# A change to a kernel

A Trainium2 kernel in Tile for eight cores. Each change is traced through the code before it is run; then its result is given, and at the end why.

## The inputs

From the reference program:

~~~python
D_MODEL = 1024
BATCH = 1
SEQ = 1024
DEPTH = 1
ATTN_HEADS = 8
ATTN_KV_HEADS = 2
ATTN_HEAD_DIM = 64
ATTN_GROUP = ATTN_HEADS // ATTN_KV_HEADS
WINDOW = 128
ATTN_BLOCK = WINDOW
ATTN_Q_WIDTH = ATTN_HEADS * ATTN_HEAD_DIM
ATTN_KV_WIDTH = ATTN_KV_HEADS * ATTN_HEAD_DIM
MLSTM_HEADS = 4
MLSTM_QK_DIM = 64
MLSTM_V_DIM = 128
MLSTM_QK_WIDTH = MLSTM_HEADS * MLSTM_QK_DIM
MLSTM_V_WIDTH = MLSTM_HEADS * MLSTM_V_DIM
MLSTM_CHUNK = 128
CONV_WIDTH = 4
D_FF = -(-(8 * D_MODEL) // (3 * 256)) * 256
NORM_EPS = 1e-6
SPLIT_SIZES = (ATTN_Q_WIDTH, ATTN_KV_WIDTH, ATTN_KV_WIDTH,
               2 * MLSTM_QK_WIDTH, MLSTM_V_WIDTH,
               MLSTM_V_WIDTH, MLSTM_HEADS, MLSTM_HEADS,
               D_MODEL, D_MODEL)
IN_WIDTH = sum(SPLIT_SIZES)
kernel_name = "hybrid_swa_sink_alibi_mlstm_gated_swiglu"
_drawn_inputs = setup_float32
def setup_float32(seed: int = 0) -> dict:
    key = jax.random.key(0)
    ks = jax.random.split(key, 20)
    f32 = jnp.float32
    def nrm(k, shape, scale):
        return jax.random.normal(k, shape, f32) * scale
    return {
        "x": nrm(ks[0], (BATCH, SEQ, D_MODEL), 1.0),
        "norm1_g": 1.0 + nrm(ks[1], (DEPTH, D_MODEL), 0.02),
        "w_in": nrm(ks[2], (DEPTH, D_MODEL, IN_WIDTH), D_MODEL ** -0.5),
        "conv_w": nrm(ks[3], (DEPTH, CONV_WIDTH, 2 * MLSTM_QK_WIDTH), CONV_WIDTH ** -0.5),
        "conv_b": nrm(ks[4], (DEPTH, 2 * MLSTM_QK_WIDTH), 0.01),
        "i_bias": nrm(ks[5], (DEPTH, MLSTM_HEADS), 0.1),
        "f_bias": jnp.linspace(3.0, 6.0, MLSTM_HEADS, dtype=f32)[None, :] + nrm(ks[6], (DEPTH, MLSTM_HEADS), 0.1),
        "mlstm_norm_g": 1.0 + nrm(ks[7], (DEPTH, MLSTM_V_WIDTH), 0.02),
        "attn_sinks": nrm(ks[8], (DEPTH, ATTN_HEADS), 0.5),
        "w_attn_branch": nrm(ks[9], (DEPTH, ATTN_Q_WIDTH, D_MODEL), ATTN_Q_WIDTH ** -0.5),
        "w_mlstm_branch": nrm(ks[10], (DEPTH, MLSTM_V_WIDTH, D_MODEL), MLSTM_V_WIDTH ** -0.5),
        "w_out": nrm(ks[11], (DEPTH, D_MODEL, D_MODEL), D_MODEL ** -0.5),
        "norm2_g": 1.0 + nrm(ks[12], (DEPTH, D_MODEL), 0.02),
        "w_ffn_gate": nrm(ks[13], (DEPTH, D_MODEL, D_FF), D_MODEL ** -0.5),
        "w_ffn_up": nrm(ks[14], (DEPTH, D_MODEL, D_FF), D_MODEL ** -0.5),
        "w_ffn_down": nrm(ks[15], (DEPTH, D_FF, D_MODEL), D_FF ** -0.5),
        "final_norm_g": 1.0 + nrm(ks[16], (D_MODEL,), 0.02),
    }
def setup_float32(seed=0):
    import zlib
    import numpy as np
    out = dict(_drawn_inputs(seed))
    spreads = {}
    factors = {'norm1_g': 3.939,
     'conv_b': 30.729,
     'i_bias': 64.0,
     'mlstm_norm_g': 8.0,
     'attn_sinks': 32.361,
     'norm2_g': 4.062,
     'final_norm_g': 8.167}
    for name, (base, spread) in spreads.items():
        noise = np.random.default_rng([zlib.crc32(name.encode()), seed]).standard_normal(out[name].shape)
        drawn = base * np.exp(spread * noise) if base else spread * noise
        out[name] = __import__('jax').numpy.asarray(drawn.astype(out[name].dtype))
    for name, factor in factors.items():
        out[name] = (out[name] * factor).astype(out[name].dtype)
    return out
def setup_inputs():
    return {k: jnp.asarray(v).astype(jnp.bfloat16) for k, v in setup_float32(0).items()}
~~~

## The kernel

This version passes the check below. Parts that the changes do not touch are left out, as marked.

~~~python
import numpy as np
import ml_dtypes
import concourse.bass as bass
from concourse import mybir
from concourse.libnrt import PhysicalAddress, get_dma_mask_from_physical, logical_to_physical_core_id
BF = mybir.dt.bfloat16
F32 = mybir.dt.float32
ACT = mybir.ActivationFunctionType
OP = mybir.AluOpType
POOL = mybir.EngineType.Pool
GROUPS = [list(range(8))]
EPS = 1e-6
P = 128
def input_shard_spec():
    return {
        "w_ffn_gate": (None, None, "hbm"),
        "w_ffn_up": (None, None, "hbm"),
        "w_ffn_down": (None, None, "hbm"),
    }
def phys_of_rank(arm, r):
    lg = arm.logical - arm.logical % 8 + r
    return logical_to_physical_core_id(lg, arm.node_id_4 & 1, trn_type="TRN2")
def xfer(arm, r, src, dst, sem, mask):
    pa = PhysicalAddress.from_phys(phys_of_rank(arm, r))
    return bass.RemoteDMATransfer(dma_engine_mask=mask, srcs=[src],
                                  dsts=[bass.Dst(dst, rid=pa.rid, pnc=pa.pnc, write_sem=sem.sem)])
# ... lines 27 to 39 left out
NRING = 9
FREE = 2
# ... lines 42 to 64 left out
def kernel(tc, ins, outs):
# ... lines 66 to 69 left out
    V, S, G, PE, SP = nc.vector, nc.scalar, nc.gpsimd, nc.tensor, nc.sync
    I32 = mybir.dt.int32
    ET = mybir.EngineType
    with tc.sbuf_pool(name="sb", bufs=1) as sb, tc.sbuf_pool(name="wr", bufs=NRING) as wr, \
            tc.psum_pool(name="ps", bufs=8) as psp, \
            tc.manual_schedule(engines={ET.PE, ET.DVE, ET.Activation, ET.Pool, ET.SP}):
        SHARE = {"dw": "t0", "prT": "t0", "pr": "t1",
                 "xs": "t13", "X2": "t5", "R2": "t14", "warm4": "warm2", "wT": "t4", "ob": "t4", "xt": "t5", "ds_": "t5", "pr": "t1", "num": "t6", "fR": "t6", "nl": "t7", "xg": "t7", "zm": "t8", "bs": "gR", "uN": "t12", "xr": "t12", "qT": "t13", "osb": "t13", "scw": "t14", "oT": "t14", "jk": "t15", "dgf2": "t15", "mq": "t16", "hT": "t16", "xo": "xo", "dgf": "t17", "dgr": "t17", "sc": "t10", "hf2": "t10", "F2": "t0", "cv": "t11", "hh": "t11", "th": "t9"}
        def T(name, shape, dt=BF):
            return sb.tile(shape, dt, name=name, tag=SHARE.get(name, name))
        def PS(name, dt=F32):
            return psp.tile([P, 512 if dt == F32 else 1024], dt, name=name, tag="ps")
# ... lines 82 to 84 left out
            def gap():
                if fill:
                    fill.pop(0)()
# ... lines 88 to 101 left out
        def after(ins_, dep):
            tc.add_manual_dep(ins_.ins, dep.ins.name, mybir.DependencyInfo(mybir.DependencyClass.Sync, mybir.DependencyReason.DATA), reason="pace")
        X = ins["x"][0]
        W = ins["w_in"][0]
# ... lines 106 to 112 left out
        def piece(out, in_):
            i = SP.dma_start(out=out, in_=in_)
            if len(stream) >= FREE + 2:
                after(i, stream[-depth[0]])
            stream.append(i)
            return i
        def wcols(src, lo, n, nk=8, dyn=None, tag="w"):
            t = wr.tile([P, 4096 if tag == "w" else 2048], BF, name=tag, tag=tag, bufs=NRING if tag == "w" else 5)
            v = t[:, 0:nk * n].rearrange("p (k c) -> p k c", k=nk)
            cs = src[:, lo:lo + n] if dyn is None else src[:, bass.ds(dyn, n)]
            cs = cs.rearrange("(k p) c -> p k c", p=P)
            m = nk // 2 if nk * n > 2048 else nk
            return v, [piece(v[:, i:i + m], cs[:, i:i + m]) for i in range(0, nk, m)]
        def mqk_piece(k, n):
            return piece(w_mqk[:, k:k + n], W[k * P:(k + n) * P, 768:1280].rearrange("(k p) c -> p k c", p=P))
        def wrows(src, lo, nk, dyn=None):
            t = wr.tile([P, 4096], BF, name="w", tag="w", bufs=NRING)
            v = t[:, 0:nk * 1024].rearrange("p (k c) -> p k c", k=nk)
            rs_ = (src[lo:lo + nk * P, :] if dyn is None else src[bass.ds(dyn, nk * P), :]).rearrange("(k p) c -> p k c", p=P)
            return v, [piece(v[:, i:min(i + 2, nk)], rs_[:, i:min(i + 2, nk)]) for i in range(0, nk, 2)]
        w_mqk = wr.tile([P, 4096], BF, name="w", tag="w", bufs=NRING)[:].rearrange("p (k c) -> p k c", k=8)
# ... lines 134 to 150 left out
        other = (pid + 1) % 2
        w_mv = wr.tile([P, 4096], BF, name="w", tag="w", bufs=NRING)[:].rearrange("p (k c) -> p k c", k=8)
# ... lines 153 to 166 left out
        for hx in (half, other):
            w_at.append(wr.tile([P, 2048], BF, name="wh", tag="wh", bufs=5)[:].rearrange("p (k c) -> p k c", k=4))
# ... lines 169 to 204 left out
        with tc.collective(replica_groups=GROUPS, shared_outs=[rU[:], rQ[:], rTo[:], rKV[:], rsc[:], ra[:], ro[:], rTA[:], rTM[:], rF[:], rR[:], rX[:], rH[:]], sems=18) as cc:
            s_u, s_to, s_q, s_kv, s_sc, s_state, s_ta, s_tm, s_f, s_r, s_x, s_h0, s_h1, s_e, s_o, *sl = cc.sems
            loc, sent = [], []
            def settle(lag):
                while len(sent) > lag:
                    slot, n, src = sent.pop(0)
                    if isinstance(n, int):
                        cc.wait_inc(slot, n, acquire_for_writing=[src], block_collective=True)
                        continue
                    for arm in tc.SwitchCoreId([POOL], n=256):
                        if n(arm):
                            cc.wait_inc(slot, n(arm), acquire_for_writing=[src], block_collective=True)
            def begin(n, src):
                settle(2)
                loc.append(sl[len(loc) % 3])
                sent.append((loc[-1], n, src))
            def pair_send(src, dst, sem):
                begin(16, src)
                for arm in tc.SwitchCoreId([POOL], n=256):
                    cc.remote_dma_fused([xfer(arm, arm.logical % 8 ^ 1, src, dst, sem, 0xffff)], local_sem=loc[-1])
                cc.wait_inc(sem, 16, acquire=[dst])
            def all_send(src, dst, sem):
                begin(14, src)
                for arm in tc.SwitchCoreId([POOL], n=256):
                    rk = arm.logical % 8
                    others = [r for r in range(8) if r != rk]
                    ms = split_masks(arm, others)
                    cc.remote_dma_fused([xfer(arm, r, src, dst[:, 7 - rk], sem, ms[r]) for r in others], local_sem=loc[-1])
                cc.wait_inc(sem, 14, acquire=[dst[:]])
            def later_send(src, dst, sem):
                settle(2)
                slot = sl[len(loc) % 3]
                loc.append(slot)
                sent.append((slot, lambda arm: 2 * (7 - arm.logical % 8), src))
                for arm in tc.SwitchCoreId([POOL], n=256):
                    rk = arm.logical % 8
                    ms = split_masks(arm, [r for r in range(8) if r != rk])
                    if rk < 7:
                        cc.remote_dma_fused([xfer(arm, r, src, dst[:, 7 - rk], sem, ms[r]) for r in range(rk + 1, 8)], local_sem=slot)
                    if rk:
                        cc.wait_inc(sem, 2 * rk, acquire=[dst[:]])
            def next_send(src, dst, sem):
                begin(8, src)
                for arm in tc.SwitchCoreId([POOL], n=256):
                    r = (arm.logical % 8 + 1) % 8
                    m = get_dma_mask_from_physical(arm.pa.phys, phys_of_rank(arm, r))
                    bits = [e for e in range(16) if m >> e & 1][:8]
                    assert len(bits) == 8
                    cc.remote_dma_fused([xfer(arm, r, src, dst, sem, sum(1 << e for e in bits))], local_sem=loc[-1])
                cc.wait_inc(sem, 8, acquire=[dst])
# ... lines 255 to 264 left out
            def warm_pe(n, w=512):
                for _ in range(n):
                    PE.matmul(pwarm[:, 0:w], lhsT=wsrc[:, 0:P], rhs=wsrc[:, 0:w], start=True, stop=True)
# ... lines 268 to 277 left out
            def dw_build(E, t):
                for j in range(4):
                    E.tensor_scalar(out=dw[:, 4 * j + t], in0=ident, scalar1=cwc[:, 4 * j + t:4 * j + t + 1], scalar2=None, op0=OP.mult)
            pu = {}
            def x_t(x_, c):
                pu[c] = [PS("pu", BF) for _ in range(2)]
                for k in range(8):
                    PE.transpose(pu[c][k // 4][:, (k % 4) * P:(k % 4 + 1) * P], x_[:, k * P:(k + 1) * P], ident)
            def u_out(a):
                V.tensor_tensor(out=uT[:, 4 * a:4 * a + 4, P:2 * P], in0=pu[1][a][:, 0:512].rearrange("p (q t) -> p q t", q=4),
                                in1=g1[:, 4 * a:4 * a + 4].unsqueeze(2).to_broadcast([P, 4, P]), op=OP.mult)
            y, b_ = T("y", [P, 4], F32), T("b_", [P, 4], F32)
            MAGIC = float(0x5f3759df)
            def chain(E, c, flag, np_=P):
                x1, y1, b1 = ms[0:np_, c:c + 1], y[0:np_, c:c + 1], b_[0:np_, c:c + 1]
                yield E.tensor_scalar(out=x1, in0=ss[0:np_, c:c + 1], scalar1=1.0 / 1024, scalar2=EPS, op0=OP.mult, op1=OP.add)
                yield E.tensor_scalar(out=y1.bitcast(I32), in0=x1.bitcast(I32), scalar1=-0.5, scalar2=MAGIC, op0=OP.mult, op1=OP.add)
                for k in (3.0, 12.0):
                    yield E.tensor_scalar(out=b1, in0=y1, scalar1=y1, scalar2=x1, op0=OP.mult, op1=OP.mult)
                    yield E.tensor_scalar(out=y1, in0=b1, scalar1=k, scalar2=y1, op0=OP.subtract, op1=OP.mult)
                yield E.tensor_scalar(out=rt[:] if c == 3 else rs[:, c:c + 1], in0=y1, scalar1=flag, scalar2=None, op0=OP.mult)
            rt, dgt, dgf = T("rt", [3, 1], F32), T("dgt", [3, 3], F32), T("dgf", [P, P], F32)
            NT = P + 3
# ... lines 301 to 307 left out
            def dw1(E, t, j):
                E.tensor_scalar(out=dw[:, 4 * j + t], in0=ident, scalar1=cwc[:, 4 * j + t:4 * j + t + 1], scalar2=None, op0=OP.mult)
# ... lines 310 to 324 left out
            def dw_act(t, js):
                for j in js:
                    S.activation(out=dw[:, 4 * j + t], in_=ident, func=ACT.Copy, scale=cwc[:, 4 * j + t:4 * j + t + 1])
# ... lines 328 to 331 left out
            def mqk_mm(t, ks):
                for k in ks:
                    PE.matmul(pm[t // 2][:, (t % 2) * NT:(t % 2 + 1) * NT], lhsT=w_mqk[:, k, t * P:(t + 1) * P], rhs=uT[:, k, 125:256],
                              start=k == 0 and t % 2 == 0, stop=k == 7 and t % 2 == 1)
            def mqk_out(a, lo, hi):
                V.tensor_tensor(out=mq[:, 2 * a:2 * a + 2, lo:hi], in0=pm[a][:, 0:2 * NT].rearrange("p (a t) -> p a t", a=2)[:, :, lo:hi],
                                in1=rep[:, 125 + lo:125 + hi].unsqueeze(1).to_broadcast([P, 2, hi - lo]), op=OP.mult)
# ... lines 339 to 367 left out
            def mv_mm(ks):
                for k in ks:
                    PE.matmul(pmv[:], lhsT=uo(k), rhs=w_mv[:, k], start=k == 0, stop=k == 7)
            mv_mm((0,))
            PE.matmul(pr_[:, P:256], lhsT=onesf[:], rhs=dgf[:], start=True, stop=True)
            mv_mm((1,))
            pb = PS("pb")
            for o, l_ in ((0, trib), (4, onesb)):
                for i in range(2):
                    PE.matmul(pb[:, o:o + 4], lhsT=l_[:], rhs=spb[:, i], start=i == 0, stop=i == 1)
            mv_mm((2,))
            PE.matmul(prh[:, 0:3], lhsT=onesf[0:3, :], rhs=dgt[:], start=True, stop=True)
            mv_mm((3,))
            V.tensor_copy(out=rep[:, P:256], in_=pr_[:, P:256])
            mqk_out(1, 3, NT)
            V.tensor_tensor(out=db[:], in0=gif[:, 0:4], in1=pb[:, 0:4], op=OP.add)
            V.tensor_copy(out=rep[:, 125:128], in_=prh[:, 0:3])
            mqk_out(1, 0, 3)
            mqk_out(0, 3, NT)
            mqk_out(0, 0, 3)
            uN = T("uN", [P, 8, P])
            G.tensor_tensor(out=uN[:], in0=uT[:, :, P:2 * P], in1=rep[:, P:2 * P].unsqueeze(1).to_broadcast([P, 8, P]), op=OP.mult)
            pair_send(uN[:], rU[:], s_u)
            def bias_build(E, hs):
                for h in hs:
                    E.tensor_scalar(out=bs[:, h], in0=ad[:], scalar1=tb[:, 24 + h:25 + h], scalar2=None, op0=OP.mult)
            bias_build(G, (4,))
            G.tensor_scalar(out=nsnk[:], in0=snk[:], scalar1=-1.0, scalar2=None, op0=OP.mult)
            pd = PS("pd", BF)
            PE.transpose(pd[0:4, 0:P], db[:], ident)
            pv = PS("pv", BF)
            PE.transpose(pv[:, 0:16], vec[:], ident[0:16, 0:16])
            V.tensor_copy(out=col[:], in_=pv[:, 0:16])
            V.tensor_tensor(out=d[:], in0=gif[:, 0:4], in1=pb[:, 0:4], op=OP.add)
            V.tensor_copy(out=nb[:], in_=pb[:, 0:4])
            V.tensor_scalar(out=sct[:, 4:8], in0=pb[:, 4:8], scalar1=-1.0, scalar2=None, op0=OP.mult)
            V.tensor_tensor_scan(out=cmT[:], data0=pd[0:4, 0:P], data1=onesb[0:4, :], initial=-3.0e38, op0=OP.max, op1=OP.mult)
            V.tensor_scalar(out=col[:, 12:16], in0=col[:, 12:16], scalar1=0.25 * 128 ** 0.5 / 16, scalar2=None, op0=OP.mult)
            V.tensor_scalar(out=hb[:], in0=cbias, scalar1=0.5, scalar2=None, op0=OP.mult)
            V.tensor_tensor(out=dgl[:], in0=ident[0:4, 0:4], in1=cmT[:, P - 1:P].to_broadcast([4, 4]), op=OP.mult)
            cv, th, qk = T("cv", [P, 4, P]), T("th", [P, 4, P]), T("qk", [P, 4, P])
            pcv = [PS("pcv") for _ in range(4)]
            def conv_mm(t):
                for j in range(4):
                    PE.matmul(pcv[t][:, 0:P], lhsT=dw[:, 4 * j + t], rhs=mq[:, t, j:j + P], start=j == 0, stop=j == 3)
            def conv_th(t):
                S.activation(out=th[:, t], in_=pcv[t][:, 0:P], func=ACT.Tanh, scale=0.5, bias=hb[:, t:t + 1])
            def conv_cv(t):
                S.activation(out=cv[:, t], in_=pcv[t][:, 0:P], func=ACT.Identity, bias=cbias[:, t:t + 1])
            def conv_qk(t):
                V.scalar_tensor_tensor(out=qk[:, t:t + 2], in0=th[:, t:t + 2], scalar=1.0, in1=cv[:, t:t + 2], op0=OP.add, op1=OP.mult)
            conv_mm(3)
            conv_mm(2)
            conv_mm(0)
            conv_mm(1)
            pc = PS("pc")
            PE.matmul(pc[:, 0:4], lhsT=cmT[:], rhs=ident[0:4, 0:4], start=True, stop=True)
            PE.matmul(pc[:, 4:8], lhsT=onesb[0:4, :], rhs=dgl[:], start=True, stop=True)
            mv_mm(range(4, 8))
            for t in (2, 3):
                conv_th(t)
                conv_cv(t)
            V.tensor_copy(out=sct[:, 0:4], in_=pc[:, 4:8])
            V.tensor_copy(out=cm[:], in_=pc[:, 0:4])
            V.tensor_tensor(out=dl[:], in0=d[:], in1=sct[:, 0:4], op=OP.subtract)
            S.activation(out=wl[:], in_=dl[:], func=ACT.Exp)
            conv_qk(2)
            all_send(sct[:], rsc, s_sc)
            for t in (0, 1):
                conv_th(t)
                conv_cv(t)
            S.activation(out=va[:, :, 0:P], in_=pmv[:].rearrange("p (h v) -> p h v", h=4), func=ACT.Copy, scale=rs[:, 1:2])
            qT, kv = T("qT", [P, 2, 2, P]), T("kv", [P, 3 * P])
            pkk, pvv, pks = PS("pkk"), PS("pvv"), PS("pks")
            for k in range(8):
                PE.matmul(pkk[:, 0:P], lhsT=w_kv[:, k, 0:P], rhs=uo(k), start=k == 0, stop=k == 7)
            pk = PS("pk", BF)
            for t in range(2):
                PE.transpose(pk[:, t * P:(t + 1) * P], qk[:, 2 + t], ident)
            for k in range(8):
                PE.matmul(pvv[:, 0:P], lhsT=uo(k), rhs=w_kv[:, k, P:256], start=k == 0, stop=k == 7)
            kw = T("kw", [P, 4, 64])
            V.scalar_tensor_tensor(out=kw[:], in0=pk[:, 0:256].rearrange("p (h x) -> p h x", h=4), scalar=1.0 / 32,
                                   in1=wl[:].unsqueeze(2).to_broadcast([P, 4, 64]), op0=OP.mult, op1=OP.mult)
            conv_qk(0)
            V.tensor_tensor(out=kr[:], in0=pkk[:, 0:P], in1=rep[:, P:2 * P], op=OP.mult)
            V.tensor_copy(out=kv[:, bass.ds(half_v * P, P)], in_=kr[:])
            pw = PS("pw")
            PE.matmul(pw[:].rearrange("p (h t) -> p h t", h=4), lhsT=ident, rhs=maskT.unsqueeze(1).to_broadcast([P, 4, P]), start=True, stop=False)
            for h in range(4):
                PE.matmul(pw[:, h * P:(h + 1) * P], lhsT=sel[:, h * P:(h + 1) * P], rhs=cmT[:], start=False, stop=h == 3)
            for i in range(2):
                S.activation(out=kv[:, bass.ds((pa_ + i) % 2 * 64 + 2 * P, 64)], in_=pvv[:, 64 * i:64 * i + 64], func=ACT.Copy, scale=rs[:, 1:2])
            pS = PS("pS")
            for h in range(4):
                PE.matmul(pS[64 * (h % 2):64 * (h % 2) + 64, (h // 2) * 129:(h // 2) * 129 + 129], lhsT=kw[:, h], rhs=va[:, h, 0:129], start=True, stop=True)
            PE.matmul(pks[:, 0:P], lhsT=swp, rhs=kr[:], start=True, stop=True)
            V.tensor_copy(out=kv[:, bass.ds(other_v * P, P)], in_=pks[:, 0:P])
            next_send(kv[:], rKV[:], s_kv)
            V.tensor_copy(out=stS[:], in_=pS[:, 0:258])
            bias_build(V, range(0, 4))
            later_send(stS[:], ra, s_state)
            bias_build(G, (5, 6, 7))
            wT = T("wT", [P, 4, P])
            for h in range(4):
                S.activation(out=wT[:, h], in_=pw[:, h * P:(h + 1) * P], func=ACT.Exp, bias=d[:, h:h + 1])
            psc = [PS("psc") for _ in range(2)]
            for h in range(4):
                o = 64 * (h % 2)
                PE.matmul(psc[h % 2][:, (h // 2) * P:(h // 2 + 1) * P], lhsT=qk[o:o + 64, 2 + h // 2], rhs=qk[o:o + 64, h // 2], start=True, stop=True)
            scw = T("scw", [P, 4, P])
            for c in (1, 0):
                pq = PS("pq")
                for t in range(2):
                    for k in range(8):
                        PE.matmul(pq[:, t * P:(t + 1) * P], lhsT=w_q[:, k, t * P:(t + 1) * P], rhs=(uN, rU)[c][:, k], start=k == 0, stop=k == 7)
                S.activation(out=qT[:, c], in_=pq[:, 0:256].rearrange("p (t x) -> p t x", t=2), func=ACT.Copy, scale=0.125)
                if c:
                    pair_send(qT[:, 1], rQ[:], s_q)
            for a in range(2):
                V.scalar_tensor_tensor(out=scw[:, a::2], in0=psc[a][:, 0:256].rearrange("p (h t) -> p h t", h=2), scalar=1.0 / 32,
                                       in1=wT[:, a::2], op0=OP.mult, op1=OP.mult)
            bl, sh, mj = T("bl", [P, 4, 8], F32), T("sh", [P, 4, 8], F32), T("mj", [P, 4, 8], F32)
            V.tensor_tensor(out=bl[:], in0=rsc[:, :, 4:8].rearrange("p s h -> p h s"), in1=tb[:, 0:8].unsqueeze(1).to_broadcast([P, 4, 8]), op=OP.mult)
            V.tensor_tensor(out=mj[:], in0=rsc[:, :, 0:4].rearrange("p s h -> p h s"), in1=tb[:, 8:16].unsqueeze(1).to_broadcast([P, 4, 8]), op=OP.add)
            V.tensor_tensor_scan(out=sh[:].rearrange("p h s -> p (h s)"), data0=tb[:, 32:64], data1=bl[:].rearrange("p h s -> p (h s)"), initial=0.0, op0=OP.mult, op1=OP.add)
            V.tensor_tensor(out=mj[:], in0=mj[:], in1=sh[:], op=OP.add)
            mp = T("mp", [P, 4], F32)
            V.tensor_reduce(out=mp[:], in_=mj[:], axis=mybir.AxisListType.X, op=OP.max)
            V.tensor_tensor(out=mp[:], in0=mp[:], in1=sh[:, :, 7], op=OP.max)
            V.tensor_tensor(out=mj[:], in0=mj[:], in1=mp[:].unsqueeze(2).to_broadcast([P, 4, 8]), op=OP.subtract)
            wg_ = T("wg_", [P, 4, 8], F32)
            S.activation(out=wg_[:], in_=mj[:], func=ACT.Exp)
            M, ex, exo = T("M", [P, 4], F32), T("ex", [P, 3, 4], F32), T("exo", [P, 3, 4], F32)
            V.tensor_tensor(out=M[:], in0=mp[:], in1=cm[:], op=OP.max)
            V.tensor_tensor(out=ex[:, 0], in0=cm[:], in1=M[:], op=OP.subtract)
            V.tensor_tensor(out=ex[:, 1], in0=mp[:], in1=M[:], op=OP.subtract)
            V.tensor_tensor(out=ex[:, 2], in0=nb[:], in1=M[:], op=OP.subtract)
            S.activation(out=exo[:], in_=ex[:], func=ACT.Exp)
            ws = T("ws", [P, 2, 8], F32)
            V.tensor_copy(out=ws[0:64], in_=wg_[0:64, 0::2])
            V.tensor_copy(out=ws[64:128], in_=wg_[64:128, 1::2])
            dgw = T("dgw", [P, 7, P])
            for j in range(7):
                V.tensor_scalar(out=dgw[:, j], in0=ident, scalar1=ws[:, 1, 1 + j:2 + j], scalar2=None, op0=OP.mult)
            pmo = PS("pmo")
            for c, u in enumerate((uN, rU)):
                for k in range(8):
                    PE.matmul(pmo[:, c * 256:(c + 1) * 256], lhsT=u[:, k], rhs=w_mo[:, k], start=k == 0, stop=k == 7)
            to = T("to", [P, 2, 256])
            S.activation(out=to[:], in_=pmo[:].rearrange("p (c x) -> p c x", c=2), func=ACT.Tanh, scale=0.5)
            pair_send(to[:, 1], rTo[:], s_to)
            nmx, es, den = T("nmx", [P, 8], F32), T("es", [P, 8], F32), T("den", [P, 8], F32)
            pr, sc = T("pr", [P, 8, 256]), T("sc", [P, 8, 256], F32)
            def softmax(hs):
                for h in hs:
                    V.tensor_tensor_reduce(out=sc[:, h], in0=SC(h), in1=bs[:, h], scale=-1.0, scalar=nsnk[:, h:h + 1], op0=OP.add, op1=OP.min, accum_out=nmx[:, h:h + 1])
                    S.activation(out=pr[:, h], in_=sc[:, h], func=ACT.Exp, scale=-1.0, bias=nmx[:, h:h + 1], accum_out=den[:, h:h + 1])
            tgA, tgM = T("tgA", [P, 2, 4, P]), T("tgM", [P, 2, 4, P])
            pgt = {}
            def gate_mm(b, wg, a, ts=(0, 1), cs=(0, 1), ks=range(8)):
                if ts[0] == 0 and cs[0] == 0:
                    pgt[b, a] = PS("pgt")
                for t in ts:
                    for c in cs:
                        u = (uN, rU)[c]
                        for k in ks:
                            PE.matmul(pgt[b, a][:, t * 256 + c * P:t * 256 + (c + 1) * P], lhsT=wg[:, k, (2 * a + t) * P:(2 * a + t + 1) * P], rhs=u[:, k], start=k == 0, stop=k == 7)
            def gate_k(b, wg, a, ks):
                if ks[0] == 0:
                    pgt[b, a] = PS("pgt")
                for t in range(2):
                    for c, u in enumerate((uN, rU)):
                        for k in ks:
                            PE.matmul(pgt[b, a][:, t * 256 + c * P:t * 256 + (c + 1) * P], lhsT=wg[:, k, (2 * a + t) * P:(2 * a + t + 1) * P], rhs=u[:, k],
                                      start=k == 0 and t == 0 and c == 0, stop=k == 7 and t == 1 and c == 1)
            def gate_act(b, a):
                S.activation(out=(tgA, tgM)[b][:, :, 2 * a:2 * a + 2].rearrange("p c t x -> p t c x"), in_=pgt[b, a][:].rearrange("p (t c x) -> p t c x", t=2, c=2), func=ACT.Tanh, scale=0.5)
            sc_ps = {a: PS("asc") for a in (0, 2, 1, 3)}
            SC = lambda h: sc_ps[2 * (h % 2) + h // 4][:, (h // 2 % 2) * 256:(h // 2 % 2 + 1) * 256]
            def scores(hs):
                for h in hs:
                    o, c = 64 * (h % 2), (0 if h % 2 == h // 4 else P)
                    for hf, src in enumerate((rKV, kv)):
                        PE.matmul(SC(h)[:, hf * P:(hf + 1) * P], lhsT=(qT[o:o + 64, 0, h // 2] if h < 4 else rQ[o:o + 64, h // 2 - 2]), rhs=src[o:o + 64, (c if hf else P - c):(c if hf else P - c) + P], start=True, stop=True)
            gate_k(0, w_ga, 0, range(4))
            scores(range(4))
            pn = [PS("pn") for _ in range(2)]
            for h in range(4):
                PE.matmul(pn[h // 2][:, (h % 2) * 129:(h % 2 + 1) * 129], lhsT=scw[:, h], rhs=va[:, h, 0:129], start=True, stop=True)
            nl = T("nl", [P, 4, 129], F32)
            for h in range(4):
                S.activation(out=nl[:, h], in_=pn[h // 2][:, (h % 2) * 129:(h % 2 + 1) * 129], func=ACT.Copy, scale=exo[:, 0, h:h + 1])
            Cb, Ca = T("Cb", [P, 2, 129]), T("Ca", [P, 129], F32)
            def carry(j):
                if j == 0:
                    V.tensor_scalar(out=Ca[:], in0=ra[:, 1, 0:129], scalar1=ws[:, 0, 1:2], scalar2=None, op0=OP.mult)
                else:
                    V.scalar_tensor_tensor(out=Cb[:, 0] if j == 6 else Ca[:], in0=ra[:, 1 + j, 0:129], scalar=ws[:, 0, 1 + j:2 + j], in1=Ca[:], op0=OP.mult, op1=OP.add)
            carry(0)
            for h in range(4):
                carry(h + 1)
                softmax((h,))
            gate_k(0, w_ga, 0, range(4, 8))
            pC = PS("pC")
            for j in range(7):
                PE.matmul(pC[:, 0:129], lhsT=dgw[:, j], rhs=ra[:, 1 + j, 129:258], start=j == 0, stop=j == 6)
            carry(5)
            V.tensor_copy(out=Cb[:, 1], in_=pC[:, 0:129])
            carry(6)
            gate_mm(0, w_ga, 1, (0,))
            gate_act(0, 0)
            scores(range(4, 8))
            pin = [PS("pin") for _ in range(2)]
            for h in range(4):
                o = 64 * (h % 2)
                PE.matmul(pin[h % 2][:, (h // 2) * 129:(h // 2 + 1) * 129], lhsT=qk[o:o + 64, h // 2], rhs=Cb[o:o + 64, h // 2], start=True, stop=True)
            softmax((4,))
            num, ssn, jk = T("num", [P, 4, 129], F32), T("ssn", [P, 4], F32), T("jk", [P, 4, P])
            for h in range(4):
                V.scalar_tensor_tensor(out=num[:, h], in0=pin[h % 2][:, (h // 2) * 129:(h // 2 + 1) * 129], scalar=exo[:, 1, h:h + 1], in1=nl[:, h], op0=OP.mult, op1=OP.add)
                S.activation(out=jk[:, h], in_=num[:, h, 0:P], func=ACT.Square, accum_out=ssn[:, h:h + 1])
            softmax((5, 6, 7))
            gate_mm(0, w_ga, 1, (1,))
            V.tensor_tensor(out=es[:], in0=snk[:], in1=nmx[:], op=OP.add)
            S.activation(out=es[:], in_=es[:], func=ACT.Exp)
            gate_act(0, 1)
            pair_send(tgA[:, 1], rTA[:], s_ta)
            gate_mm(1, w_gm, 0)
            dn, rn0 = T("dn", [P, 4], F32), T("rn0", [P, 4], F32)
            hh, dgr = T("hh", [P, 4, P]), T("dgr", [P, 4, P])
            prT = T("prT", [P, 8, 2, P])
            pp = [PS("pp", BF) for _ in range(2)]
            for a in range(2):
                for q in range(8):
                    h, hf = 4 * a + q // 2, q % 2
                    PE.transpose(pp[a][:, q * P:(q + 1) * P], pr[:, h, hf * P:(hf + 1) * P], ident)
            V.scalar_tensor_tensor(out=dn[:], in0=num[:, :, 128], scalar=-1.0, in1=num[:, :, 128], op0=OP.mult, op1=OP.max)
            V.tensor_tensor(out=dn[:], in0=dn[:], in1=exo[:, 2], op=OP.max)
            def hh_half(i):
                hs = bass.ds((half_v, other_v)[i] * 2, 2)
                V.scalar_tensor_tensor(out=hh[:, hs], in0=(to[:, 0], rTo[:])[i].rearrange("p (h v) -> p h v", h=2), scalar=1.0,
                                       in1=num[:, hs, 0:P], op0=OP.add, op1=OP.mult)
            hh_half(0)
            V.tensor_tensor(out=dn[:], in0=dn[:], in1=dn[:], op=OP.mult)
            hh_half(1)
            V.scalar_tensor_tensor(out=rn0[:], in0=dn[:], scalar=128 * EPS, in1=ssn[:], op0=OP.mult, op1=OP.add)
            rn = rsqrt16("rn", rn0[:], 4, (
                lambda: V.tensor_tensor(out=den[:], in0=den[:], in1=es[:], op=OP.add),
                lambda: V.reciprocal(out=den[:], in_=den[:]),
                lambda: V.tensor_copy(out=prT[:, 4:8], in_=pp[1][:].rearrange("p (h f t) -> p h f t", h=4, f=2))))
            for i in range(2):
                S.copy(out=prT[:, 2 * i:2 * i + 2], in_=pp[0][:, 512 * i:512 * i + 512].rearrange("p (h f t) -> p h f t", h=2, f=2))
            gate_mm(1, w_gm, 1, (0,))
            gate_act(1, 0)
            po = PS("po")
            for h in (0, 1, 4, 5, 6, 7, 2, 3):
                for hf in range(2):
                    PE.matmul(po[:, h * 64:(h + 1) * 64], lhsT=prT[:, h, hf], rhs=(rKV[:, 2 * P + 64 * (1 - h // 4):3 * P - 64 * (h // 4)], kv[:, 2 * P + 64 * (h // 4):2 * P + 64 * (h // 4) + 64])[hf], start=hf == 0, stop=hf == 1)
            for h in range(2):
                V.tensor_scalar(out=dgr[:, h], in0=ident, scalar1=rn[:, h:h + 1], scalar2=None, op0=OP.mult)
                S.activation(out=dgr[:, 2 + h], in_=ident, func=ACT.Copy, scale=rn[:, 2 + h:3 + h])
            osb = T("osb", [P, 512])
            V.tensor_tensor(out=osb[:].rearrange("p (h c) -> p h c", h=8), in0=po[:].rearrange("p (h c) -> p h c", h=8),
                            in1=den[:].unsqueeze(2).to_broadcast([P, 8, 64]), op=OP.mult)
            z, zm = T("z", [P, 8, P]), T("zm", [P, 8, P])
            tgv = ((tgA[:, 0], rTA[:]), (tgM[:, 0], rTM[:]))
            def branch_mm(w, src, hx):
                py = PS("py")
                for t in range(4):
                    for k in range(4):
                        PE.matmul(py[:, t * P:(t + 1) * P], lhsT=w[hx][:, k, t * P:(t + 1) * P], rhs=src[:, k], start=k == 0, stop=k == 3)
                return py
            def branch_out(py, b, hx, dst):
                V.scalar_tensor_tensor(out=dst[:, 4 * hx:4 * hx + 4], in0=tgv[b][hx], scalar=1.0,
                                       in1=py[:].rearrange("p (t c) -> p t c", t=4), op0=OP.add, op1=OP.mult)
            def z_add(hx):
                V.tensor_tensor(out=z[:, 4 * hx:4 * hx + 4], in0=z[:, 4 * hx:4 * hx + 4], in1=zm[:, 4 * hx:4 * hx + 4], op=OP.add)
            poT, phT = PS("poT", BF), [PS("phT") for _ in range(2)]
            oT, hT = T("oT", [P, 4, P]), T("hT", [P, 4, P])
            gate_mm(1, w_gm, 1, (1,), (0,))
            gate_mm(1, w_gm, 1, (1,), (1,), range(4))
            for k in range(4):
                PE.matmul(phT[k // 2][:, (k % 2) * P:(k % 2 + 1) * P], lhsT=hh[:, k], rhs=dgr[:, k], start=True, stop=True)
            for k in range(2):
                S.activation(out=hT[:, k], in_=phT[0][:, k * P:(k + 1) * P], func=ACT.Copy, scale=col[:, 12 + k:13 + k])
                V.tensor_scalar(out=hT[:, 2 + k], in0=phT[1][:, k * P:(k + 1) * P], scalar1=col[:, 14 + k:15 + k], scalar2=None, op0=OP.mult)
            gate_mm(1, w_gm, 1, (1,), (1,), range(4, 8))
            gate_act(1, 1)
            for k in range(4):
                PE.transpose(poT[:, k * P:(k + 1) * P], osb[:, k * P:(k + 1) * P], ident)
            V.tensor_scalar(out=oT[:], in0=poT[:, 0:512].rearrange("p (k t) -> p k t", k=4), scalar1=0.5, scalar2=None, op0=OP.mult)
            pair_send(tgM[:, 1], rTM[:], s_tm)
            warm2 = T("warm2", [P, 1], F32)
            S.activation(out=warm2[:], in_=onesf[:, 0:1], func=ACT.Silu)
            ym0 = branch_mm(w_ml, hT, 0)
            branch_out(ym0, 1, 0, zm)
            ya0 = branch_mm(w_at, oT, 0)
            branch_out(ya0, 0, 0, z)
            z_add(0)
            ya1 = branch_mm(w_at, oT, 1)
            branch_out(ya1, 0, 1, z)
            ym1 = branch_mm(w_ml, hT, 1)
            branch_out(ym1, 1, 1, zm)
            z_add(1)
            px = [PS("px") for _ in range(3)]
            xc = (slice(0, 512), slice(512, 768), slice(768, 1024))
            s2 = T("s2", [P, 2], F32)
            x2b, fR = T("x2b", [P, 1024]), T("fR", [P, 8, P])
            pf = [PS("pf", BF) for _ in range(4)]
            pfk = lambda k: pf[k // 2][:, (k % 2) * P:(k % 2 + 1) * P]
            r0, dgf2 = T("r0", [P, 1], F32), T("dgf2", [P, 2, P])
            def out_mm(a, ks):
                for k in ks:
                    PE.matmul(px[a][:, 0:xc[a].stop - xc[a].start], lhsT=z[:, k], rhs=w_o[k // 4][:, k % 4, xc[a]], start=k == 0, stop=k == 7)
            def x2_out(a, lo=0, hi=None):
                hi = hi or xc[a].stop - xc[a].start
                cs = slice(xc[a].start + lo, xc[a].start + hi)
                V.tensor_tensor(out=x2b[:, cs], in0=px[a][:, lo:hi], in1=xo[:, cs], op=OP.add)
            def x2_t(ks):
                for k in ks:
                    PE.transpose(pfk(k), x2b[:, k * P:(k + 1) * P], ident)
            for a in range(3):
                out_mm(a, range(4))
            out_mm(0, range(4, 8))
            x2_out(0, 0, 256)
            x2_out(0, 256, 512)
            out_mm(1, range(4, 8))
            x2_out(1)
            out_mm(2, (4,))
            x2_t((0, 1))
            out_mm(2, (5, 6))
            x2_t((2, 3))
            out_mm(2, (7,))
            x2_out(2)
            for k in range(4):
                S.activation(out=fR[:, k], in_=pfk(k), func=ACT.Copy, scale=g2[:, k:k + 1])
            x2_t((4, 5))
            S.activation(out=junk[:, 0:512], in_=x2b[:, 0:512], func=ACT.Square, accum_out=s2[:, 0:1])
            S.activation(out=junk[:, 512:1024], in_=x2b[:, 512:1024], func=ACT.Square, accum_out=s2[:, 1:2])
            def fR_out(k):
                V.tensor_tensor(out=fR[:, k:k + 2], in0=pf[k // 2][:, 0:256].rearrange("p (t c) -> p t c", t=2), in1=g2[:, k:k + 2].unsqueeze(2).to_broadcast([P, 2, P]), op=OP.mult)
            widths = (512, 512, 384)
            wg_t, off = [], 0
            for n in widths:
                wg_t.append((wcols(ins["w_ffn_gate"][0], off, n)[0], wcols(ins["w_ffn_up"][0], off, n)[0]))
                depth[0] = 2 + len(wg_t) // 2
                off += n
            wd_t = [wr.tile([P, 4096], BF, name="w", tag="w", bufs=NRING)[:].rearrange("p (k c) -> p k c", k=8) for _ in range(3)]
            wd = lambda ft: wd_t[ft // 8][:, ft % 8]
            for lo in (0, 4, 8, 11, 15, 16, 20):
                n = {0: 4, 4: 4, 8: 3, 11: 4, 15: 1, 16: 4, 20: 2}[lo]
                row = (half if lo < 11 else other) * 1408 + (lo if lo < 11 else lo - 11) * P
                piece(wd_t[lo // 8][:, lo % 8:lo % 8 + n], ins["w_ffn_down"][0][bass.ds(row, n * P), :].rearrange("(k p) c -> p k c", p=P))
            SP.dma_start(out=fgb[:], in_=ins["final_norm_g"].rearrange("(a f) -> a f", a=1)[:, bass.ds(half * 512, 512)].broadcast_to([P, 512]))
            hf2, F2, R2, X2 = T("hf2", [P, 2, 11, P]), T("F2", [P, 2, 8, P]), T("R2", [P, 2, P], F32), T("X2", [P, 2, 512])
            slot = (half_v, other_v)
            rf2 = [T("rf2", [P, P], F32), rR]
            def ffn_mm(p_, w, nt, src):
                for t in range(nt):
                    for k in range(8):
                        PE.matmul(p_[:, t * P:(t + 1) * P], lhsT=w[:, k, t * P:(t + 1) * P], rhs=src[:, k], start=k == 0, stop=k == 7)
            def ffn_rep(r_):
                prp = PS("prp")
                V.tensor_scalar(out=dgf2[:, 0], in0=ident, scalar1=r_, scalar2=None, op0=OP.mult)
                V.scalar_tensor_tensor(out=dgf2[:, 1], in0=ident, scalar=r_, in1=dgf2[:, 0], op0=OP.mult, op1=OP.subtract)
                for i in range(2):
                    PE.matmul(prp[:, 0:P], lhsT=onesb[:], rhs=dgf2[:, i], start=i == 0, stop=i == 1)
                S.activation(out=rf2[0][:], in_=prp[:, 0:P], func=ACT.Copy, scale=1.0 / 16)
            def ffn_act(i, r_, dst, p1, p2):
                n = widths[i]
                nt = n // P
                v3 = lambda t: t[:, 0:n].rearrange("p (t c) -> p t c", t=nt)
                r4 = r_.unsqueeze(1).to_broadcast([P, nt, P])
                gR = sb.tile([P, 512], F32, name="gR", bufs=1)
                sgt, uR = sb.tile([P, 512], BF, name="sgt", bufs=2), sb.tile([P, 512], BF, name="uR", bufs=2)
                V.tensor_tensor(out=v3(gR), in0=v3(p1), in1=r4, op=OP.mult)
                S.activation(out=sgt[:, 0:n], in_=gR[:, 0:n], func=ACT.Silu)
                V.tensor_tensor(out=v3(uR), in0=v3(p2), in1=r4, op=OP.mult)
                V.tensor_tensor(out=dst, in0=v3(uR), in1=v3(sgt), op=OP.mult)
            def hf_first(c):
                return hf2[:].rearrange("p c f t -> p (c f) t")[:, bass.ds(slot[c] * 11, 4)]
            def to_slot(c, f_, r_, x_):
                V.tensor_copy(out=F2[:].rearrange("p c k t -> p (c k) t")[:, bass.ds(slot[c] * 8, 8)], in_=f_)
                V.tensor_copy(out=R2[:].rearrange("p c t -> p (c t)")[:, bass.ds(slot[c] * P, P)], in_=r_)
                V.tensor_copy(out=X2[:].rearrange("p c t -> p (c t)")[:, bass.ds(slot[c] * 512, 512)], in_=x_)
            def ffn_up(i, c):
                p1, p2 = PS("p1"), PS("p2")
                ffn_mm(p1, wg_t[i][0], widths[i] // P, F2[:, c])
                ffn_mm(p2, wg_t[i][1], widths[i] // P, F2[:, c])
                ffn_act(i, R2[:, c], hf2[:, c, 4 * i:4 * i + widths[i] // P], p1, p2)
            p1, p2 = PS("p1"), PS("p2")
            def p1_k(ks, p_=p1, w=wg_t[0][0]):
                for k in ks:
                    for t in range(4):
                        PE.matmul(p_[:, t * P:(t + 1) * P], lhsT=w[:, k, t * P:(t + 1) * P], rhs=fR[:, k], start=k == 0 and t == 0, stop=k == 7 and t == 3)
            p1_k((0, 1))
            fR_out(4)
            x2_t((6, 7))
            fR_out(6)
            pair_send(fR[:], rF[:], s_f)
            p1_k(range(2, 8))
            V.tensor_tensor(out=r0[:], in0=s2[:, 0:1], in1=s2[:, 1:2], op=OP.add)
            V.tensor_scalar(out=r0[:], in0=r0[:], scalar1=1.0 / 1024, scalar2=EPS, op0=OP.mult, op1=OP.add)
            r2 = rsqrt16("r2", r0[:], 1)
            p1_k(range(8), p2, wg_t[0][1])
            ffn_rep(r2[:])
            pair_send(rf2[0][:], rR[:], s_r)
            begin(16, x2b[:])
            for arm in tc.SwitchCoreId([POOL], n=256):
                lo = 512 * (1 - arm.logical % 2)
                cc.remote_dma_fused([xfer(arm, arm.logical % 8 ^ 1, x2b[:, lo:lo + 512], rX[:], s_x, 0xffff)], local_sem=loc[-1])
            cc.wait_inc(s_x, 16, acquire=[rX[:]])
            ffn_act(0, rf2[0][:], hf_first(0), p1, p2)
            to_slot(0, fR[:], rf2[0][:], x2b[:, bass.ds(half_v * 512, 512)])
            p1, p2 = PS("p1"), PS("p2")
            ffn_mm(p1, wg_t[0][0], 4, rF)
            ffn_mm(p2, wg_t[0][1], 4, rF)
            to_slot(1, rF[:], rR[:], rX[:])
            ffn_act(0, rR[:], hf_first(1), p1, p2)
            epsc = T("epsc", [P, 1], F32)
            V.memset(epsc[:], EPS)
            V.memset(ro[:, 0, :, 256:260], 0.0)
            ffn_up(1, 0)
            ffn_up(1, 1)
            ffn_up(2, 0)
            pair_send(hf2[:, 0], rH[:, 0], s_h0)
            ffn_up(2, 1)
            pair_send(hf2[:, 1], rH[:, 1], s_h1)
            settle(0)
            warm4 = T("warm4", [P, 1], F32)
            S.activation(out=warm4[:], in_=onesf[:, 0:1], func=ACT.Sqrt)
            def down(c, p_, lo, n, first=True):
                for ft in range(22):
                    src = (hf2, rH)[ft // 11][:, c, ft % 11]
                    PE.matmul(p_[:, 0:n], lhsT=src, rhs=wd(ft)[:, lo:lo + n], start=first and ft == 0, stop=ft == 21)
            def row_out(c, lo, n, x_, i):
                S.activation(out=junk[:, lo:lo + n], in_=x_, func=ACT.Square, accum_out=ro[:, 0, c, 256 + i:257 + i])
                V.tensor_tensor(out=ro[:, 0, c, lo // 2:(lo + n) // 2].bitcast(BF), in0=x_, in1=fgb[:, lo:lo + n], op=OP.mult)
            def mask0(arm, r):
                return get_dma_mask_from_physical(phys_of_rank(arm, r), phys_of_rank(arm, 0))
            def gather_send(c, sem, lo=0, hi=260):
                loc.append(sl[len(loc) % 3])
                sent.append((loc[-1], lambda arm: arm.logical % 8 and bin(mask0(arm, arm.logical % 8)).count("1"), ro[:, 0, c, lo:hi]))
                for arm in tc.SwitchCoreId([POOL], n=256):
                    rk = arm.logical % 8
                    if rk:
                        cc.remote_dma_fused([xfer(arm, 0, ro[:, 0, c, lo:hi], ro[:, rk, c, lo:hi], sem, mask0(arm, rk))], local_sem=loc[-1])
            r4 = T("r4", [P, 2, 4], F32)
            oo = outs[0][0].rearrange("(q c p) (a n) -> p q c a n", p=128, c=2, a=2)
            def finish(c, sem, parts):
                of = wr.tile([P, 4096], BF, name="w", tag="w", bufs=NRING)[:].rearrange("p (q a f) -> p q a f", q=4, a=2)
                for arm in tc.SwitchCoreId([POOL, ET.DVE, ET.Activation, ET.SP], n=256):
                    if arm.logical % 8:
                        continue
                    n = sum(bin(mask0(arm, r)).count("1") for r in range(1, 8))
                    cc.wait_inc(sem, n * parts // 16, acquire=[ro[:, 1:8, c]])
                    V.tensor_reduce(out=r4[:, c], in_=ro[:, :, c, 256:260].rearrange("p (q a) f -> p q a f", a=2), axis=mybir.AxisListType.XY, op=OP.add)
                    S.activation(out=r4[:, c], in_=r4[:, c], func=ACT.Sqrt, scale=1.0 / 1024, bias=epsc[:])
                    V.reciprocal(out=r4[:, c], in_=r4[:, c])
                    for q in range(4):
                        for a, a_ in ((0, 1), (1, 2)) if q == 0 and c else ((0, 2),):
                            V.tensor_scalar(out=of[:, q, a:a_], in0=ro[:, 2 * q + a:2 * q + a_, c, 0:256].bitcast(BF), scalar1=r4[:, c, q:q + 1], scalar2=None, op0=OP.mult)
                            (S if a else SP).dma_start(out=oo[:, q, c, a:a_], in_=of[:, q, a:a_])
            pE, pO = [PS("pdn") for _ in range(2)], [PS("pdn") for _ in range(3)]
            xr, xs, xs2 = T("xr", [P, 512], F32), T("xs", [P, 256], F32), T("xs2", [P, P], F32)
            for i in range(2):
                cs = slice(256 * i, 256 * i + 256)
                down(0, pE[i], 256 * i, 256)
                V.tensor_tensor(out=xr[:, cs], in0=pE[i][:, 0:256], in1=X2[:, 0, cs], op=OP.add)
                row_out(0, 256 * i, 256, xr[:, cs], i)
            gather_send(0, s_e)
            down(1, pO[0], 0, 256)
            V.tensor_tensor(out=xs[:], in0=pO[0][:, 0:256], in1=X2[:, 1, 0:256], op=OP.add)
            row_out(1, 0, 256, xs[:], 0)
            finish(0, s_e, 16)
            down(1, pO[1], 256, 128)
            V.tensor_tensor(out=xs2[:], in0=pO[1][:, 0:128], in1=X2[:, 1, 256:384], op=OP.add)
            row_out(1, 256, 128, xs2[:], 1)
            gather_send(1, s_o, 0, 192)
            PE.matmul(pO[2][:, 0:128], lhsT=ident, rhs=X2[:, 1, 384:512], start=True, stop=False)
            down(1, pO[2], 384, 128, False)
            row_out(1, 384, 128, pO[2][:, 0:128], 2)
            gather_send(1, s_o, 192, 260)
            finish(1, s_o, 32)
            settle(0)
~~~

## The check

Each version is built for the chip and then run in the instruction-level simulator with its race detector on. The run must end, and the outputs must be finite and agree with the reference within bounds. A version can fail by a data race, a semaphore race, a deadlock, NaN or inf, wrong values, a read of memory that it has not written, or a refusal by the build. The simulator fills memory that was never written with NaN and refuses most reads of bytes that still belong to an earlier tile. Tile gives a tile its slot at its first write; tiles of one tag take their slots in the order in which the code first writes them, while other ready work may be reordered; a deadlock over slots is found when the kernel is built.

## Change 1, to the kernel above

~~~diff
--- before.py
+++ after.py
@@ -565,14 +565,14 @@
                 else:
                     V.scalar_tensor_tensor(out=Cb[:, 0] if j == 6 else Ca[:], in0=ra[:, 1 + j, 0:129], scalar=ws[:, 0, 1 + j:2 + j], in1=Ca[:], op0=OP.mult, op1=OP.add)
             carry(0)
+            carry(1)
             for h in range(4):
-                carry(h + 1)
+                carry(h + 2)
                 softmax((h,))
             gate_k(0, w_ga, 0, range(4, 8))
             pC = PS("pC")
             for j in range(7):
                 PE.matmul(pC[:, 0:129], lhsT=dgw[:, j], rhs=ra[:, 1 + j, 129:258], start=j == 0, stop=j == 6)
-            carry(5)
             V.tensor_copy(out=Cb[:, 1], in_=pC[:, 0:129])
             carry(6)
             gate_mm(0, w_ga, 1, (0,))
@@ -840,14 +840,16 @@
             down(1, pO[0], 0, 256)
             V.tensor_tensor(out=xs[:], in0=pO[0][:, 0:256], in1=X2[:, 1, 0:256], op=OP.add)
             row_out(1, 0, 256, xs[:], 0)
+            gather_send(1, s_o, 0, 128)
+            settle(1)
             finish(0, s_e, 16)
             down(1, pO[1], 256, 128)
             V.tensor_tensor(out=xs2[:], in0=pO[1][:, 0:128], in1=X2[:, 1, 256:384], op=OP.add)
             row_out(1, 256, 128, xs2[:], 1)
-            gather_send(1, s_o, 0, 192)
+            gather_send(1, s_o, 128, 192)
             PE.matmul(pO[2][:, 0:128], lhsT=ident, rhs=X2[:, 1, 384:512], start=True, stop=False)
             down(1, pO[2], 384, 128, False)
             row_out(1, 384, 128, pO[2][:, 0:128], 2)
             gather_send(1, s_o, 192, 260)
-            finish(1, s_o, 32)
+            finish(1, s_o, 48)
             settle(0)
~~~

### Trace

1. The diff, hunk by hunk.
   - Hunk 1: `carry(1)` moves ahead of the loop, the loop calls `carry(h + 2)`, and the later `carry(5)` goes. It touches `Ca`, `Cb[:, 0]`, `ra`, `ws`.
   - Hunk 2a: adds `gather_send(1, s_o, 0, 128)`, touching `ro[:, 0, 1, 0:128]`, `s_o` and a local slot, then `settle(1)`.
   - Hunk 2b: the second send becomes columns 128 to 192.
   - Hunk 2c: `finish(1, s_o, 32)` becomes 48.

2. Carries. Old order: 0, then 1, 2, 3, 4 in the loop, then 5, 6. New order: 0, 1, then h=0 gives 2, h=1 gives 3, h=2 gives 4, h=3 gives 5, then 6. Each index runs once and in the same order, so the recurrence on `Ca` is unchanged. `j == 6` still writes `Cb[:, 0]`, after carry 5.

3. Are the inputs of the earlier carries ready? carry(1) reads `ra[:, 2, 0:129]` and `ws[:, 0, 2:3]`. The `ra` bytes come from an earlier memset and, on the ranks that receive, from `later_send(stS[:], ra, s_state)`, whose waits precede this place and acquire all of `dst`; carry(0) reads the same tensor. `ws` is written by two copies earlier. carry(5) reads `ra[:, 6]` and `ws[:, 0, 6:7]`, from the same writers. Between neighbouring Vector ops the read after write on `Ca` is a tracked tile dependency. `softmax` uses `sc`, `nmx`, `pr`, `den`, none of which alias `Ca`, and the first writes of `Ca`, `Cb` and `sc` keep their order. This hunk is harmless.

4. Is the data of the new send written? `row_out(1, 0, 256, ...)` writes `ro[:, 0, 1, 0:128]` through the bf16 bitcast (lo//2=0, 256//2=128) and accumulates into column 256. The send reads exactly 0:128. The next `row_out(1, 256, 128, ...)` writes columns 128:192 and 257, and the last writes 192:256 and 258. So in-flight sources 0:128 and 128:192 are never rewritten. Sends cover 0:128, 128:192, 192:260, which is all 260 columns once. Column 259 comes from the memset. Complete, with no overlap in source or in destination `ro[:, rk, 1, lo:hi]`.

5. Local slots. Fifteen names are unpacked from 18 semaphores, so `sl` has 3. Let the c=0 send take slot A. Then the new send takes B, 128:192 takes C, and 192:260 takes A again. Question: can A's second use meet a wait meant for the first? Before the change there were three sends on A, B, C and no reuse; now there are four. `settle(1)` runs with `sent` = [A, B], length 2 > 1, and pops A: Pool waits for the c=0 count. The third c=1 send comes later on Pool, so A's increments are ordered behind that wait. Without `settle(1)` this would be a semaphore race; that line closes it. At the end `sent` = [B, C, A], and `settle(0)` waits each.

6. Arms of that settle. `n` is a lambda, so the switch branch is taken. Rank 0 gets `0 and ...` = 0, so no wait and, by `if rk:`, no send either. Rank 3 waits the bit count of its mask, equal to the engines used by its send. Counts on a slot reused after a rank-dependent wait already arise from `later_send`, whose slot later serves `begin` users.

7. The shared semaphore `s_o`. Let n be the sum of mask bits over ranks 1 to 7. Each send round adds n at rank 0. Three rounds add 3n, and `n * 48 // 16` = 3n, exactly. With 32 it would have passed early. No other wait uses `s_o`. `s_e` still has one round and 16 parts. A mask has at most 16 bits, so 3n is at most 336; the Trainium skill does not say a semaphore's top value, so nothing printed makes this a fault.

8. Could the new Pool wait hang? Pool order on a sender: c=0 send, c=1 first send (needs the Vector write of `row_out`), wait on A. The A count depends only on that sender's own DMA completion. On rank 0 Pool then reaches `finish(0, s_e, 16)`, which needs the others' first sends, all issued before their `settle(1)`. No sender waits on rank 0's finish, so no cycle forms.

9. Does `finish(0)` collide with arriving c=1 data at rank 0? It reads `ro[:, :, 0, ...]`; arrivals land in `ro[:, 1:8, 1, 0:128]`. The c index separates the bytes. `finish(1)` acquires `ro[:, 1:8, 1]` after 3n, and its own row 0 is ordered by the tracked `row_out` writes. Neither `of` tile nor its tag changes.

10. Weighing. No operand shape, bank or pool size changes. The riskiest new access is the reuse of slot A by the fourth gather send, closed by `settle(1)`; next is the `s_o` total, closed by 48. What remains is builder behaviour around the extra switch and wait, forms already used elsewhere. The forecast is a pass.

Verdict before the run: it passes the check (chance of passing: 92 in 100).

### Result

The version passed the check.

## Why change 1 passed

A near version failed with a semaphore race:

~~~text
concourse.bass_interp.WorkerRaceCondition: Worker process crashed during simulation: 3 (exit code 1), 4 (exit code 1), 5 (exit code 1), 6 (exit code 1), 7 (exit code 1), 8 (exit code 1)
Worker 3 raised bass_rust.SemaphoreRace: Pool (I-20744) waits for semaphore $117 collective_16_88 >= 78, which can be met by Pool (I-5360) (incremented it to 78) and also by Pool (I-6496) (incremented it to 94): on hardware the wait may pass after either.
(The other workers' errors are in this exception's `raised`, and on stderr.)
~~~

From that version to this one:

~~~diff
--- before.py
+++ after.py
@@ -842,5 +842,5 @@
             row_out(1, 0, 256, xs[:], 0)
             gather_send(1, s_o, 0, 128)
-            settle(2)
+            settle(1)
             finish(0, s_e, 16)
             down(1, pO[1], 256, 128)
~~~

The fragile place is the three-slot ring `sl`, since `begin` and `later_send` call `settle(2)` but `gather_send` does not. The base kernel had three gather sends, one per slot. The change makes four, so the send of columns 192 to 260 takes the same slot as `gather_send(0, s_e)`.

`settle(1)` keeps this right. At that point `sent` holds two entries, so it pops the c=0 send and issues `cc.wait_inc(..., block_collective=True)`. A plain `wait_inc` on such a slot does not itself hold the Pool queue, but this form runs as a real Pool wait and holds this collective's later sends. The slot's first count is therefore met before its second increment can be issued.

With `settle(2)` nothing is popped, because two is not more than two. The wait for the c=0 send is issued only by the final `settle(0)`, after the last send. The message fits: the wait for 78 on `$117` can be met by Pool I-5360 reaching 78 or Pool I-6496 reaching 94. The message does not name the source lines; likely they are the c=0 send and the 192 to 260 send, 16 apart.

The deciding rule comes from the message: a wait must not be satisfiable by an increment that it did not count and that is ordered neither after the wait nor after the increments that it counted. `s_o` also balances, three rounds against `n * 48 // 16`.

On a chip. No chip run of this version is shown, and a pass in the simulator leaves that open.

The trace in hindsight. The forecast was right. Step 5 decided it: it followed the ring to the fourth gather send, found the reused slot, and named `settle(1)` as the closing line; the near version's failure confirms it.

Step 8 is false in "On rank 0 Pool then reaches `finish(0, s_e, 16)`, which needs the others' first sends": that `cc.wait_inc` has no `block_collective`, so it holds no Pool queue, and later accesses of the acquired `ro[:, 1:8, c]` wait. The no-cycle conclusion stands. Step 10 is false in "No operand shape, bank or pool size changes": the send of columns 0 to 192 is split into 0 to 128 and 128 to 192, so its operand shapes change. Step 4 had already checked that these columns are covered once.

The pass settles for the simulator step 7's doubt about the `s_o` total and step 10's about the extra switch. The mask counts in steps 6 to 8 come from unprinted functions; step 7's bound of 336 recounts correctly.

To carry over. When a send is added to a path that takes slots from a small semaphore ring without settling itself, count sends against slots and check that a blocking wait for the slot's earlier send precedes its reuse, or that the reuse is otherwise ordered after that send's increments. Test the settle bound with the actual list length: here 1 pops an entry and 2 pops none.
